# A change to a kernel

A Trainium2 kernel in Tile. Each change is traced through the code before it is run; then its result is given, and at the end why.

## The inputs

From the reference program:

~~~python
D_MODEL = 1024
BATCH = 1
SEQ = 512
DEPTH = 1
GRID_W = 64
CTX_LEN = 256
N_ADA = 6
DIFF_HEADS = 8
DIFF_DH = 64
Q_W = 2 * DIFF_HEADS * DIFF_DH
K_W = 2 * DIFF_HEADS * DIFF_DH
V_W = DIFF_HEADS * 2 * DIFF_DH
ATTN_OUT = V_W
Q_BLK = 128
ROPE_BASE = 10000.0
SGU_CHUNK = 128
SGU_GROUPS = 8
SGU_W = 1024
SGU_GROUP_W = SGU_W // SGU_GROUPS
Z_W = 2 * SGU_W
GATE_W = 2 * D_MODEL
IN_W = Q_W + K_W + V_W + Z_W + GATE_W
PEER_HEADS = 8
PEER_N_KEYS = 128
PEER_N_EXPERTS = PEER_N_KEYS * PEER_N_KEYS
PEER_TOPK = 16
PEER_PK_DIM = 128
PEER_Q_DIM = 2 * PEER_PK_DIM
PEER_BLK = 128
RMS_EPS = 1e-6
DEPTH_2 = 2
N_MIXERS = 2
RWKV_HEAD = 64
RWKV_HEADS = D_MODEL // RWKV_HEAD
DECAY_LORA = 64
AAA_LORA = 64
MV_LORA = 32
GATE_LORA = 160
GN_EPS = 64e-5
N_RWKV_BRANCHES = 6
ATT_HEADS = 16
QK_HEAD = 64
V_HEAD = 64
Q_LORA = 256
KV_LORA = 128
IDX_HEADS = 8
IDX_DIM = 64
TOPK_MAX = 256
Q_BLOCK = 128
DSA_IN = Q_LORA + KV_LORA + IDX_DIM + IDX_HEADS
REL_BUCKETS = 32
REL_MAX_DIST = 128
def setup_inputs(seed=0):
    out = dict(first_inputs(seed))
    for name, value in second_inputs(seed + 1).items():
        if name != "x":
            out[name + "_2"] = value
    return out
def setup_inputs(seed=0):
    import zlib
    import numpy as np
    out = dict(_drawn_inputs(seed))
    spreads = {}
    factors = {'g_pre_mix': 4.968,
     'g_post_mix': 6.045,
     'g_post_ffn': 8.0,
     'b_gate': 8.0,
     'lambda_q1': 4.087,
     'lambda_q2': 8.0,
     'lambda_k2': 3.921,
     'subln_g': 7.364,
     'sgu_ln_g': 7.849,
     'sgu_ln_b': 7.892,
     'sgu_b': 7.763,
     'rwkv_w1_2': 5.348,
     'rwkv_w2_2': 5.242,
     'rwkv_a0_2': 5.475,
     'rwkv_k_k_2': 8.0,
     'rwkv_k_a_2': 5.014,
     'rwkv_lnx_g_2': 8.0,
     'rwkv_lnx_b_2': 8.0,
     'dsa_q_norm_g_2': 8.0,
     'dsa_kv_norm_g_2': 8.0,
     'dsa_kidx_g_2': 8.0,
     'dsa_kidx_b_2': 8.0,
     'ffn_conv_b_2': 5.959}
    for name, (base, spread) in spreads.items():
        noise = np.random.default_rng([zlib.crc32(name.encode()), seed]).standard_normal(out[name].shape)
        drawn = base * np.exp(spread * noise) if base else spread * noise
        out[name] = __import__('jax').numpy.asarray(drawn.astype(out[name].dtype))
    for name, factor in factors.items():
        out[name] = (out[name] * factor).astype(out[name].dtype)
    return out
~~~

## The kernel

This version passes the check below. Parts that the changes do not touch are left out, as marked.

~~~python
import math
from contextlib import ExitStack
import numpy as np
import concourse.bass as bass
import concourse.tile as tile
from concourse import mybir
F32 = mybir.dt.float32
F32R = mybir.dt.float32r
BF16 = mybir.dt.bfloat16
U32 = mybir.dt.uint32
AF = mybir.ActivationFunctionType
OP = mybir.AluOpType
# ... lines 13 to 214 left out
class Builder:
# ... lines 216 to 226 left out
    def split(self, src, hi, lo, he="act", le="dve"):
# ... lines 228 to 234 left out
        (nc.vector if le == "dve" else nc.gpsimd).tensor_tensor(lo, src, hi.bitcast(F32), op=OP.subtract)
# ... lines 236 to 392 left out
    def phase_in(self, cx):
# ... lines 394 to 400 left out
        with ExitStack() as c:
            sp = c.enter_context(self.pool(name="in_s", bufs=1))
            wp = c.enter_context(self.pool(name="in_w", bufs=3))
# ... lines 404 to 463 left out
        def context():
            for k in range(KT):
# ... lines 466 to 473 left out
                yield
        return context()
    def ada_rest(self, ctx):
# ... lines 477 to 489 left out
        yield
        for i in range(32):
# ... lines 492 to 494 left out
            yield
# ... lines 496 to 500 left out
        yield
# ... lines 502 to 513 left out
    def phase_proj(self, ctx):
# ... lines 515 to 521 left out
        with ExitStack() as c:
            tp = c.enter_context(self.pool(name="sg_t", bufs=2))
            pp = c.enter_context(self.pool(name="sg_p", bufs=2, space=PSUM))
            with ExitStack() as cz:
# ... lines 526 to 534 left out
                bg, cx = self.context
                for half in range(2):
                    slabs = [ws.get(), ws.get()]
                    for t in range(4):
# ... lines 539 to 541 left out
                        next(bg, None)
# ... lines 543 to 578 left out
            bg = self.ada_rest(c)
            for i in range(8):
                slab = ws.get()
                for m in range(2):
# ... lines 583 to 585 left out
                    next(bg, None)
                    if j % 2:
                        next(bg, None)
# ... lines 589 to 595 left out
            for i in range(4):
                slab = ws.get()
                for m in range(2):
# ... lines 599 to 601 left out
                    next(bg, None)
                    next(bg, None)
# ... lines 604 to 606 left out
            for _ in bg:
                pass
# ... lines 609 to 883 left out
    def to_t(self, tiles, scale, bias, hi, lo, tp):
        nc = self.nc
        for k in range(KT):
# ... lines 887 to 889 left out
            if scale is None:
                self.split(px, hi[:, k], lo[:, k])
            else:
                h = tp.tile([128, 512], F32, name="mga", tag="mga")
                nc.vector.tensor_scalar(h, px, scale[:, k:k + 1], bias[:, k:k + 1], op0=OP.mult, op1=OP.add)
                self.split(h, hi[:, k], lo[:, k], "act", "pool" if k % 2 else "dve")
    def phase_peer(self):
# ... lines 897 to 901 left out
        with ExitStack() as c:
# ... lines 903 to 962 left out
            def between():
                nonlocal spent, n
                n += 1
                while spent < total * (n - 24) / (8 * len(EARLY) - 24):
                    d = next(work, None)
# ... lines 968 to 978 left out
            for _ in work:
                pass
# ... lines 981 to 1088 left out
    def route(self, ctx, val, idx, ss, iota, pp):
# ... lines 1090 to 1098 left out
        def choose(t):
# ... lines 1100 to 1106 left out
            yield 0.6
            for h in range(8):
# ... lines 1109 to 1117 left out
                yield 2.0
# ... lines 1119 to 1127 left out
            yield 1.0
# ... lines 1129 to 1132 left out
            yield 0.6
# ... lines 1134 to 1136 left out
            for a in range(2):
                for h in range(0, 8, 2):
# ... lines 1139 to 1145 left out
                    yield 1.2
            for p in pend:
                reduce(*p)
            yield 1.2
# ... lines 1150 to 1155 left out
            yield 0.5
# ... lines 1157 to 1161 left out
                blocks[q // 8] = gp.tile([128, 128, 32], F32, name="gs", tag="gs")
            gs = blocks[q // 8]
            pg = pp.tile([128, 4, 128], F32, name="psc", tag="psc")
            for r in range(4):
                nc.tensor.matmul(pg[:, r], ob[:, r], oa[:, r], start=True, stop=True)
            nc.scalar.copy(gs[:, :, q % 8 * 4:q % 8 * 4 + 4].rearrange("p i t -> p t i"), pg)
            if q % 8 == 7:
                nc.sync.dma_start(out=self.d_g[q // 8], in_=blocks.pop(q // 8))
        def spread(q):
            tt = tts[q // 32]
            k = q % 32 * 4
            oa = op_.tile([128, 4, 128], F32, name="oa", tag="oa")
            ob = op_.tile([128, 4, 128], F32, name="ob", tag="ob")
            V.tensor_tensor(oa, iota.unsqueeze(1).to_broadcast([128, 4, 128]), tt[:, 0, k:k + 4].unsqueeze(2).to_broadcast([128, 4, 128]), op=OP.is_equal)
            for r in range(4):
                V.tensor_scalar(ob[:, r], iota, tt[:, 1, k + r:k + r + 1], tt[:, 2, k + r:k + r + 1], op0=OP.is_equal, op1=OP.mult)
            queue.append((q, oa, ob))
            if len(queue) > 2:
                place()
        def steps():
            yield from choose(0)
            for t in range(4):
                nxt = choose(t + 1) if t < 3 else iter(())
                debt = 0.0
                for q in range(32 * t, 32 * t + 32):
                    spread(q)
                    yield 1.65
                    debt += choice / 30
                    while debt > 0:
                        d = next(nxt, None)
                        if d is None:
                            break
                        debt -= d
                        yield d
                yield from nxt
            while queue:
                place()
                yield 0.9
        choice = 0.6 + 16.0 + 1.6 + 8 * 1.2 + 1.2 + 0.5
        return steps(), 4 * choice + 128 * 1.65 + 1.8
    def phase_rwkv(self, d_src, d_dst):
        nc, A = self.nc, self.A
        dt = self.dram.tile
        self.d_r = dt([8, 128, 512], F32, name="d_r")
        self.d_p = dt([8, 128, 520], F32, name="d_p")
        self.d_pi = dt([8, 128, 512], F32, name="d_pi")
        self.d_a = dt([8, 128, 512], F32, name="d_a")
        self.d_gt = dt([4, 128, 1024], F32, name="d_gt")
        self.d_rv = dt([4, 128, 1024], F32, name="d_rv")
        self.d_l1 = dt([8, 128, 8, 128], F32, name="d_l1")
        self.d_l2 = dt([8, 128, 8, 128], F32, name="d_l2")
        self.d_bk = dt([8, 128, 8, 128], F32, name="d_bk")
        self.d_rt = dt([8, 128, 8, 64], F32, name="d_rt")
        self.d_u = dt([16, 8, 64, 64], F32, name="d_u")
        self.d_y = dt([16, 8, 64, 64], F32, name="d_y")
        with ExitStack() as c:
            rp = c.enter_context(self.pool("rw_c"))
            rwc = rp.tile([128, A["rwc"].shape[1]], F32, name="rwc")
            nc.sync.dma_start(out=rwc, in_=A["rwc"])
            pc = rp.tile([128, 8, 8], F32, name="pc")
            bon = rp.tile([128, 4, 16], F32, name="bon")
            with ExitStack() as c2:
                self.acc_pool(c2)
                self.rwkv_prep(c2, rwc, pc, bon)
            self.right.close()
            with ExitStack() as c2:
                self.acc_pool(c2, 2)
                self.rwkv_chain(c2, rwc, pc, bon, d_src, d_dst)
    def rwkv_prep(self, c, rwc, pc, bon):
        nc, A, ws = self.nc, self.A, self.ws
        V, G, S_ = nc.vector, nc.gpsimd, nc.scalar
        mask = rwc[:, 0:128].rearrange("p (a t) -> p a t", a=2)
        bo = rwc[:, 384:512]
        acc = lambda: self.acc.tile([128, 512], F32, name="acc", tag="acc")
        sp = c.enter_context(self.pool("rg_s"))
        oka = sp.tile([128, 8], F32, name="oka")
        mixall = self.cols[:, COLS["mix0"][0]:COLS["mix5"][1]].rearrange("p (a k) -> p a k", a=6)
        V.tensor_scalar(oka, self.colv("k_a"), -1.0, 1.0, op0=OP.mult, op1=OP.add)
        xp = c.enter_context(self.pool("rg_x", 8))
        for t in range(2, 4):
# ... lines 1242 to 1249 stand in the diff
                    h = xp.tile([128, 512], F32R, name="xmh", tag="xmh")
                    l = xp.tile([128, 512], F32R, name="xml", tag="xml")
                    f = tmp(k)
                    fs.append(f)
                    V.scalar_tensor_tensor(f, xx[:, k], mixall[:, i, k:k + 1], xT[:, k], op0=OP.mult, op1=OP.add)
                    S_.copy(h, f)
                    out.append((h, l))
# ... lines 1257 to 1262 stand in the diff
            l = slab[1].rearrange("p (k c) -> p k c", k=KT)
            cs = slice(m * 128, m * 128 + 128)
            for k in range(KT):
                self.mm3(ps, (h[:, k, cs], l[:, k, cs]), x[k], first and k == 0, last and k == KT - 1)
        with ExitStack() as c2:
            lp = c2.enter_context(self.pool("rl_s"))
            lt = c2.enter_context(self.pool("rl_t", 2))
            e0 = lp.tile([128, 520], F32, name="e0")
# ... lines 1271 to 1277 stand in the diff
            gl = lp.tile([128, 2, 512], F32R, name="gl")
            slab = ws.get()
            ps = acc()
            gt(slab, 0, mixed(3, in_w), ps, True, False)
            gt(slab, 1, mixed(4, in_w), ps, False, True)
            x = mixed(5, in_w)
            u = lt.tile([128, 512], F32, name="lu", tag="lu")
            S_.activation(u[0:64], ps[0:64], AF.Tanh)
            S_.copy(u[64:128], ps[64:128])
            self.split(u, uh, ul)
            slab = ws.get()
# ... lines 1289 to 1304 stand in the diff
                    o = lt.tile([128, 512], F32, name="lo", tag="P" if j % 2 else "lo")
                    S_.activation(o, ps, AF.Sigmoid, bias=self.colv("a0")[:, j - 8:j - 7])
                    S_.dma_start(out=self.d_a[j - 8], in_=o)
            slab = ws.get()
            for t in range(4):
                for half in range(2):
                    o = lt.tile([128, 512], F32, name="go", tag="P" if half else "lo")
                    ps = acc()
                    for m in range(2):
                        cs = slice(m * 1024 + half * 512, m * 1024 + half * 512 + 512)
                        ts_ = slice(t * 128, t * 128 + 128)
                        self.mm3(ps, (gh[:, m, ts_], gl[:, m, ts_]), (slab[0][:, cs], slab[1][:, cs]), m == 0, m == 1)
                    S_.copy(o, ps)
                    S_.dma_start(out=self.d_gt[t, :, half * 512:half * 512 + 512], in_=o)
            def products(j):
                wp = lt.tile([128, 8, 65], F32, name="wp", tag="lu")
                G.memset(wp[:, :, 0:1], 0.0)
                S_.activation(wp[:, :, 1:65], wsig[:, j].rearrange("p (c t) -> p c t", c=8), AF.Exp, scale=-math.exp(-0.5))
                P = lt.tile([128, 8, 65], F32, name="P", tag="P")
                V.tensor_tensor_scan(P.rearrange("p c t -> p (c t)"), wp.rearrange("p c t -> p (c t)"), e0, 0.0, op0=OP.mult, op1=OP.add)
                nc.sync.dma_start(out=self.d_p[j], in_=P.rearrange("p c t -> p (c t)"))
                G.tensor_scalar(pc[:, j], P[:, :, 64], 1.0, 0.0, op0=OP.mult, op1=OP.add)
                Pi = wsig[:, j]
                V.reciprocal(Pi.rearrange("p (c t) -> p c t", c=8), P[:, :, 1:65])
                nc.sync.dma_start(out=self.d_pi[j], in_=Pi)
            ws.lo_eng = "pool"
            for q in range(4):
                slab = ws.get()
                for m in range(2):
                    products(2 * q + m)
# ... lines 1335 to 1341 stand in the diff
        halves = ((0, slice(0, 64)), (1, slice(64, 128)))
        c8 = lambda a: a.rearrange("p (c t) -> p c t", c=8)
        with ExitStack() as c2:
            lp = c2.enter_context(self.pool("rp_l", 2))
            bp = c2.enter_context(self.pool("rp_b"))
            pp = c2.enter_context(self.pool("rp_p", 2, space=PSUM))
            ar = bp.tile([128, 2, 2, 8, 64], F32, name="ar")
            G.memset(ar, 0.0)
            st = {}
            def front(j):
                r = lp.tile([128, 512], F32, name="rj", tag="rj")
                a = bp.tile([128, 512], F32, name="aj", tag="aj")
                P = lp.tile([128, 8, 65], F32, name="P", tag="P")
                Pi = lp.tile([128, 8, 64], F32, name="Pi", tag="Pi")
                nc.sync.dma_start(out=P.rearrange("p c t -> p (c t)"), in_=self.d_p[j])
                nc.sync.dma_start(out=r, in_=self.d_r[j])
                nc.sync.dma_start(out=Pi.rearrange("p c t -> p (c t)"), in_=self.d_pi[j])
                nc.sync.dma_start(out=a, in_=self.d_a[j])
                st[j] = [r, a, P, Pi]
            f2 = lambda a: a.rearrange("p a t -> p (a t)")
            def scores(j):
                bk = st[j][4]
                la = bp.tile([128, 8, 2, 64], F32, name="la", tag="la")
                l2 = bp.tile([128, 8, 2, 64], F32, name="l2", tag="l2")
                st[j] += [la, l2]
                for q in range(4):
                    ps = pp.tile([128, 512], F32, name="rps", tag="rps")
                    for i in range(2):
                        for hp in range(2):
                            nc.tensor.matmul(ps[:, i * 256 + hp * 128:i * 256 + hp * 128 + 128], f2(bk[:, 2 * q + i, hp:hp + 2]),
                                             ar[:, hp, :, 2 * q + i], start=True, stop=True)
                    pv = ps.rearrange("p (x a t) -> p x a t", x=4, a=2)
                    for a_, dst in ((0, la), (1, l2)):
                        V.tensor_tensor(dst[:, 2 * q:2 * q + 2].rearrange("p c h t -> p (c h) t"), pv[:, :, a_],
                                        mask[:, a_].unsqueeze(1).to_broadcast([128, 4, 64]), op=OP.mult)
            def spill(j):
                r, a, P, Pi, bk, la, l2 = st.pop(j)
                bkn = bp.tile([128, 8, 2, 64], F32, name="bkn", tag="bkn")
                for hp, rs in halves:
                    pt = pp.tile([128, 8, 64], F32, name="rpt", tag="rpt")
                    for i in range(8):
                        nc.tensor.transpose(pt[:, i], f2(bk[rs, i, hp:hp + 2]), self.ident[rs, rs])
                    S_.copy(bkn[:, :, hp], pt)
                    if hp == 0:
                        yield
                pb = acc()
                for t in range(4):
                    nc.tensor.matmul(pb[:, 2 * t:2 * t + 2], r[:, t * 128:t * 128 + 128], bo[:, 0:128:64], start=True, stop=True)
                S_.copy(bon[:, :, 2 * j:2 * j + 2], pb[:, 0:8].rearrange("p (t h) -> p t h", h=2))
                for hp, rs in halves:
                    nc.sync.dma_start(out=self.d_u[2 * j + hp].rearrange("c s t -> s c t"), in_=la[rs, :, hp])
                    ro = halves[1 - hp][1]
                    nc.sync.dma_start(out=self.d_l1[j, ro, :, 64 * hp:64 * hp + 64], in_=la[ro, :, hp])
                for d, t in ((self.d_l2, l2), (self.d_bk, bkn)):
                    nc.sync.dma_start(out=d[j].rearrange("p c x -> p (c x)"), in_=t.rearrange("p c h t -> p (c h t)"))
            front(0)
            for j in range(9):
                if j < 8:
                    if j % 2 == 0:
                        slab = ws.get()
                    r, a, P, Pi = st[j]
                    psk = acc()
                    gt(slab, j % 2, x, psk)
                    if j == 7:
                        x = mixed(2, lambda k: xx[:, k])
                    sq = bp.tile([128, 512], F32, name="sq", tag="sq")
                    kcol = self.colv("k_k")[:, j:j + 1]
                    S_.activation(sq, psk, AF.Square, scale=kcol)
                    kk = bp.tile([128, 512], F32, name="kk", tag="kk")
                    S_.activation(kk, psk, AF.Copy, scale=kcol)
                    f = bp.tile([128, 512], F32, name="f", tag="f")
                    G.tensor_scalar(f, a, self.colv("k_a")[:, j:j + 1], oka[:, j:j + 1], op0=OP.mult, op1=OP.add)
                if j > 0:
                    scores(j - 1)
                if j < 8:
                    pn = acc()
                    for t in range(4):
                        nc.tensor.matmul(pn[:, 2 * t:2 * t + 2], sq[:, t * 128:t * 128 + 128], bo[:, 0:128:64], start=True, stop=True)
                    rn = lp.tile([128, 8], F32, name="rn", tag="rn")
                    S_.activation(rn, pn[:, 0:8], AF.Sqrt)
# ... lines 1422 to 1424 left out
                if j > 0:
                    sp_ = spill(j - 1)
                    next(sp_)
# ... lines 1428 to 1431 left out
                if j > 0:
                    next(sp_, None)
                if j < 8:
# ... lines 1435 to 1441 left out
                    for hp, rs in halves:
                        V.scalar_tensor_tensor(ar[rs, hp, 0], c8(kk)[rs], -1.0, P[rs, :, 0:64], op0=OP.mult, op1=OP.mult)
                        nc.sync.dma_start(out=self.d_l1[j, rs, :, 64 * hp:64 * hp + 64], in_=ar[rs, hp, 0])
                    for hp, rs in halves:
                        G.tensor_tensor(ar[rs, hp, 1], c8(r)[rs], P[rs, :, 1:65], op=OP.mult)
# ... lines 1447 to 1451 left out
        with ExitStack() as c2:
# ... lines 1453 to 1456 left out
            tmp = bp.tile([128, 4 * 225], F32, name="tmp")
# ... lines 1458 to 1460 left out
            def solve():
                G.memset(Y, 0.0)
                G.memset(Y[:, 0:4096:65], 1.0)
                for s in range(14, -1, -1):
                    n = 15 - s
                    pr = tmp[:, 0:4 * n * n].rearrange("p (b t u) -> p b t u", b=4, t=n)
# ... lines 1467 to 1487 left out
    def rwkv_chain(self, c, rwc, pc, bon, d_src, d_dst):
# ... lines 1489 to 1530 left out
        def levels(ci):
# ... lines 1532 to 1543 left out
            for q in range(2):
# ... lines 1545 to 1548 left out
                yield 1
            for q in range(2):
                S_.copy(T2[:, cs[q]], mm(UM, W, q))
                yield 1
            for q in range(2):
                p = mm(Y, T2, q)
                yield 1
# ... lines 1556 to 1558 left out
                yield 1
            for q in range(2):
                S_.copy(T2[:, cs[q]], mm(U, W, q))
                yield 1
            for q in range(2):
                p = mm(T2, Y, q)
                V.tensor_tensor(Y[:, cs[q]], Y[:, cs[q]], p, op=OP.add)
                yield 1
        def read(ci, d, pY):
            L1, L2, BK, RT, R1, R2 = d
            ts_ = slice(64 * (ci % 2), 64 * (ci % 2) + 64)
            for q in range(4):
# ... lines 1571 to 1575 left out
                yield 1
        def output(t, pY):
# ... lines 1578 to 1595 left out
            for i in range(2):
# ... lines 1597 to 1600 left out
                yield 0
                yield 0
            for i in range(2):
                V.tensor_reduce(s[:, 1, h8[i]], hv(sq[:, e[i]]), axis=AX.X, op=OP.add)
                S_.activation(s[:, 1, h8[i]], s[:, 1, h8[i]], AF.Sqrt, bias=egn, scale=1.0 / 64)
                yield 0
            for i in range(2):
                V.reciprocal(s[:, 2, h8[i]], s[:, 1, h8[i]])
                V.tensor_tensor(hv(y[:, e[i]]), hv(y[:, e[i]]), bc(s[:, 2, h8[i]]), op=OP.mult)
                yield 0
            for i in range(2):
                V.tensor_tensor(y[:, e[i]], y[:, e[i]], g[:, e[i]], op=OP.mult)
                yield 0
                V.tensor_tensor(y[:, e[i]], y[:, e[i]], v[:, e[i]], op=OP.add)
                yield 0
            if t == 0:
                slabs.extend(ws.get() for _ in range(4))
            oh = op_.tile([128, 8, 128], F32R, name="ohh", tag="ohh")
            ol = op_.tile([128, 8, 128], F32R, name="ohl", tag="ohl")
            for q in range(2):
# ... lines 1621 to 1625 left out
                yield 1
            pos = [self.acc.tile([128, 512], F32, name="acc", tag="acc") for _ in range(2)]
            for kh, half in ((0, 0), (0, 1), (1, 0), (1, 1)):
                for k in range(4 * kh, 4 * kh + 4):
                    w = [a.rearrange("p (k c) -> p k c", k=4)[:, k % 4] for a in slabs[2 * half + kh]]
                    self.mm3(pos[half], (oh[:, k], ol[:, k]), w, k == 0, k == KT - 1)
                    if k % 2:
                        yield 1
# ... lines 1634 to 1638 left out
            yield 0
            yield from self.ln_tile(op_, x, lg, lb)
            nc.sync.dma_start(out=d_dst[t], in_=x)
        def work(gens, n):
            while gens and n > 0:
                g = gens.pop(0)
                v = next(g, None)
# ... lines 1646 to 1656 left out
        for _ in levels(0):
            pass
        first = ws.ng
        bg = []
        for ci in range(8):
# ... lines 1662 to 1668 left out
            bg = lv + bg
# ... lines 1670 to 1679 left out
            work(bg, ns)
# ... lines 1681 to 1685 left out
            work(bg, ns)
# ... lines 1687 to 1702 left out
            bg.insert(0, rd)
            must = lv + [rd]
            while any(g in bg for g in must):
                work(bg, 1)
            if ci % 2:
                bg.append(output(ci // 2, pY))
        while bg:
            work(bg, 1)
        ws.ahead = 2
    def ln_tile(self, sp, x, lg, lb):
# ... lines 1713 to 1719 left out
        yield 0
        for i in range(2):
            e = slice(512 * i, 512 * i + 512)
            nc.vector.tensor_scalar(x[:, e], x[:, e], mv[:, 0:1], rs, op0=OP.subtract, op1=OP.mult)
            yield 0
            nc.vector.tensor_tensor(x[:, e], x[:, e], lg[:, e], op=OP.mult)
            nc.gpsimd.tensor_tensor(x[:, e], x[:, e], lb[:, e], op=OP.add)
            yield 0
# ... lines 1728 to 1774 left out
    def phase_ffn(self, i, d_src, d_dst):
        nc, tc, A, ws = self.nc, self.tc, self.A, self.ws
        V = nc.vector
        with ExitStack() as c:
# ... lines 1779 to 1817 left out
            for g in range(3):
                for _ in range((4, 8, 2)[g]):
# ... lines 1820 to 1837 left out
    def phase_dsa(self, d_src, d_dst):
# ... lines 1839 to 1847 left out
        with ExitStack() as c:
# ... lines 1849 to 1854 left out
            with ExitStack() as c1:
# ... lines 1856 to 1952 left out
                def select():
                    for i in range(1, 4):
# ... lines 1955 to 1965 left out
                        yield
                    for i in range(1, 4):
# ... lines 1968 to 1971 left out
                        for r in range(16):
# ... lines 1973 to 1975 left out
                            yield
                        V.tensor_tensor(wk, wk, sc, op=OP.is_equal)
                        V.tensor_scalar(negm[i], wk, -1.0e30, None, op0=OP.mult)
                        yield
                bg = select()
                for _ in range(3):
                    next(bg)
                w = ws.get()
                for j in range(8):
                    proj_t(w, j, d_q, 1024, 0.125)
                    for _ in range(3):
                        next(bg, None)
                w = ws.get()
                for j in range(8):
                    proj_t(w, j, d_k, 0)
                    for _ in range(3):
                        next(bg, None)
# ... lines 1993 to 1999 left out
                for _ in bg:
                    pass
# ... lines 2002 to 2079 left out
~~~

## The check

Each version is built for the chip and then run in the instruction-level simulator with its race detector on. The run must end, and the outputs must be finite and agree with the reference within bounds. A version can fail by a data race, a semaphore race, a deadlock, NaN or inf, wrong values, a read of memory that it has not written, or a refusal by the build. The simulator fills memory that was never written with NaN and refuses most reads of bytes that still belong to an earlier tile. Tile gives a tile its slot at its first write; tiles of one tag take their slots in the order in which the code first writes them, while other ready work may be reordered; a deadlock over slots is found when the kernel is built.

## Change 1, to the kernel above

~~~diff
--- before.py
+++ after.py
@@ -1242,8 +1242,7 @@
             self.shift_turn(t)
         self.late.close()
         xT, xx = self.xT, self.xx
-        def mixed(i, tmp):
-            out = []
+        def mixing(i, tmp, out):
             fs = []
             for k in range(KT + 1):
                 if k < KT:
@@ -1257,6 +1256,11 @@
                 if k > 0:
                     h, l = out[k - 1]
                     (V if k % 3 == 0 else G).tensor_tensor(l, fs[k - 1], h.bitcast(F32), op=OP.subtract)
+                yield
+        def mixed(i, tmp):
+            out = []
+            for _ in mixing(i, tmp, out):
+                pass
             return out
         def gt(slab, m, x, ps, first=True, last=True):
             h = slab[0].rearrange("p (k c) -> p k c", k=KT)
@@ -1271,7 +1275,6 @@
             nc.sync.dma_start(out=e0, in_=A["rwe"])
             wsig = lp.tile([128, 8, 512], F32, name="wsig")
             in_w = lambda k: wsig[:, k]
-            in_t = lambda k: lt.tile([128, 512], F32, name="xm", tag="P" if k % 2 else "lo")
             uh = lp.tile([128, 512], F32R, name="uh")
             ul = lp.tile([128, 512], F32R, name="ul")
             gh = lp.tile([128, 2, 512], F32R, name="gh")
@@ -1289,16 +1292,18 @@
             for m in range(2):
                 ps = acc()
                 gt(slab, m, x, ps)
-                if m:
-                    x = mixed(0, in_w)
                 u = lt.tile([128, 512], F32, name="lu", tag="lu")
                 S_.activation(u, ps, AF.Sigmoid)
                 self.split(u, gh[:, m], gl[:, m])
             slab = ws.get()
+            x = []
+            bg = mixing(0, in_w, x)
             for j in range(16):
                 ps = acc()
                 cs = slice(j * 128, j * 128 + 128)
                 self.mm3(ps, (slab[0][:, cs], slab[1][:, cs]), (uh, ul), True, True)
+                if j > 6:
+                    next(bg, None)
                 if j < 8:
                     S_.activation(wsig[:, j], ps, AF.Sigmoid, bias=self.colv("w0")[:, j:j + 1])
                 else:
@@ -1335,7 +1340,7 @@
                     ps = acc()
                     gt(slab, m, x, ps)
                     if q == 3 and m:
-                        x = mixed(1, in_t)
+                        x = mixed(1, in_w)
                     o = lt.tile([128, 512], F32, name="lo", tag="lo")
                     S_.copy(o, ps)
                     S_.dma_start(out=self.d_r[2 * q + m], in_=o)
~~~

### Trace

1. The diff, hunk by hunk.
 - Hunk 1: `mixed(i, tmp)` becomes a generator `mixing(i, tmp, out)`. It touches xp tags `xmh`/`xml` (8 slots each) and the scratch returned by `tmp(k)`.
 - Hunk 2: adds one `yield` per trip of `range(KT + 1)`, and a wrapper `mixed` that drains the generator.
 - Hunk 3: removes `in_t`, which used lt tags `P` and `lo`.
 - Hunk 4: removes `x = mixed(0, in_w)` ahead of the j loop. It adds `x = []`, `bg = mixing(0, in_w, x)` and `next(bg, None)` for j > 6. Scratch is `wsig[:, k]`.
 - Hunk 5: `mixed(1, in_t)` becomes `mixed(1, in_w)`, again with scratch in `wsig`.

2. Does the wrapper still give the same lists? KT is 1024/128 = 8, as the code's 8-slab tiles `[128, 8, 512]` agree. The body runs for k = 0..8. Trips 0..7 append `(h, l)`, and trips 1..8 write `l` for k-1. The `for _ in mixing(...)` loop drains all nine, so `mixed` returns eight complete pairs. The last `l` comes from trip 8, which ends at the ninth yield. This closes.

3. Does the spread generator finish before `x` is read? `if j > 6` holds for j = 7..15, which is nine trips. At j = 7, k = 0 writes `f0`, `h0`. At j = 11, k = 4 writes `f4`, `h4` and then `l3`. At j = 14, k = 7 writes `f7`, `h7`, `l6`. At j = 15, k = 8 writes only `l7`. The next reader is `gt(slab, m, x, ps)` in the q loop, which comes after the gate loop. All eight pairs are therefore written, under the same list object `x`. No unwritten read arises here.

4. Can the xp slots deadlock? Eight `xmh` and eight `xml` tiles are held by `x = mixed(5, in_w)`. Their last readers are the two `gt(slab, m, x, ps)` calls for m = 0 and 1, both written before `x = []`. The new `h0` is first written at j = 7, behind those matmuls. The split of `u` and the mm3 calls at j use `uh`/`ul` and not these slots. A ninth tile of a tag only waits on a matmul that is already issued. No cycle is formed.

5. What does `wsig` hold when the generator writes it? In the j loop, `S_.activation(wsig[:, j], ps, AF.Sigmoid, bias=self.colv("w0")[:, j:j + 1])` runs for j = 0..7. These are the decay gates. Their reader is in `products(j)`: `S_.activation(wp[:, :, 1:65], wsig[:, j]..., AF.Exp, scale=-math.exp(-0.5))`, called as `products(2 * q + m)` in the later q loop. The contents must survive from the j loop to the q loop.

6. The loop by hand, with the new call in place.
 - j = 0..6: `wsig[:, 0]` to `wsig[:, 6]` receive sigmoids, and the generator is idle.
 - j = 7: `next(bg, None)` comes first. It runs k = 0 and writes `f = wsig[:, 0]` through `V.scalar_tensor_tensor(f, xx[:, k], ..., xT[:, k], ...)`. The sigmoid of j = 0 is gone. The sigmoid of j = 7 is then written to `wsig[:, 7]`.
 - j = 8: k = 1 overwrites `wsig[:, 1]`.
 - j = 11: k = 4 overwrites `wsig[:, 4]`.
 - j = 14: k = 7 overwrites `wsig[:, 7]`.
 After the loop all eight blocks hold the interpolated activations. Nothing writes sigmoids there again before `products(0)`. Before the change, `mixed(0, in_w)` filled `wsig` first and the sigmoids replaced the scratch afterwards. The new order is the reverse.

7. Is this a race? Both writes and the read go through one tile. Each overlap is a WAW or RAW dependency in program order, and Tile orders it. There is no race, only a deterministic loss of the gates.

8. What do the lost gates do to the numbers? With sigmoids, each factor is exp(-0.6065·s) with s in (0, 1), so it lies between 0.545 and 1. Now s is `xT + mix·xx`, a signed and unbounded activation. Where it is negative the factor exceeds 1, for example exp(0.6065·2) = 3.4. `V.tensor_tensor_scan` multiplies 64 of these per chunk, and `P[:, :, 64]` goes to `pc`. The chain carries state over eight chunks, 512 steps. A channel whose mean is -0.3 gains 0.6065·0.3·512 = 93 in the exponent, beyond fp32's limit near 88. Even with mean zero and unit spread, the exponent spreads by about 0.6065·√512 = 13.7. The largest of 1024 channels then comes near 45.

9. Does a later line meet that growth? `output` reduces a tile `sq` into `s[:, 1, ...]`, takes `AF.Sqrt` and then `V.reciprocal`. If `sq` holds squares of y, as its name and the normalisation suggest, a value above about e^44 overflows to inf there. A state past e^88 gives inf in the matmuls. The exact lines of the chain and the distribution of `xT` are left out. Overflow is therefore likely but not proved. The fallback is finite values that are grossly wrong.

10. Hunk 5: does `mixed(1, in_w)` damage anything live? It runs at q = 3, m = 1, after `products(7)`. By then each `wsig[:, j]` has been read by Exp, rewritten as `Pi` by `V.reciprocal`, and sent out by `nc.sync.dma_start(out=self.d_pi[j], in_=Pi)`. Tile makes the overwrite of `wsig[:, k]` wait for that DMA's completion. The later `front` reads Pi from `d_pi`, not from `wsig`. The scratch is safe there.

11. Are the operands legal? `wsig[:, k]` is [128, 512] F32 in SBUF and was already the scratch of `mixed(5, in_w)`. Removing `in_t` adds no space. The subtract still pairs SBUF tiles that both start at partition 0. GpSimd touches no PSUM. No refusal by the build is found.

12. Weighing. The certain fault is step 6: all eight decay blocks are overwritten before `products` reads them, on every schedule. It raises no race, stall or unwritten read. How it shows depends on magnitude. A recurrence meant to decay now grows over 512 steps, and inf on the way would be met before any comparison of outputs. The forecast is overflow to inf or NaN, with finite wrong values as the close second.

Verdict before the run: it produces NaN or inf (chance of passing: 2 in 100).

### Result

The version produced NaN or inf.

~~~text
NonfiniteError: P_18272 has 5 nan elements, 0.48828125%
~~~

## Trying a fix

Step 6 found the fault: `mixing(0, in_w, x)` overwrites the gates in `wsig` before `products` reads them. The 5 NaN elements in `P_18272`, 0.48828125% or 5 of 1024, likely show the growth of step 8. Each scratch block must be finished with before its sigmoid is written.

~~~diff
--- before.py
+++ after.py
@@ -1299,10 +1299,10 @@
             x = []
             bg = mixing(0, in_w, x)
+            next(bg)
             for j in range(16):
                 ps = acc()
                 cs = slice(j * 128, j * 128 + 128)
                 self.mm3(ps, (slab[0][:, cs], slab[1][:, cs]), (uh, ul), True, True)
-                if j > 6:
-                    next(bg, None)
+                next(bg, None)
                 if j < 8:
                     S_.activation(wsig[:, j], ps, AF.Sigmoid, bias=self.colv("w0")[:, j:j + 1])
~~~

Trip 0 runs before the loop, and iteration j runs trip j + 1, which takes the last read of `wsig[:, j]` before the sigmoid replaces it. Trip 8 falls at j = 7, so all eight pairs exist and all eight gates survive until `products`. No tile is added, and the `xmh` and `xml` slots wait only on earlier matmuls. The remaining risk is a fault in left-out code or around `mixed(1, in_w)`, which looks small. Chance of passing: 92 in 100.

The patched version passed the check.

The run confirms that the eight gates survive once each scratch block is released before its sigmoid; the patched version was not run on a chip. This cures the fault and keeps the spread. It gives up the trips at j = 8 to 15, so mixing now ends at j = 7. "must be finished with before its sigmoid is written" holds only for scratch in `wsig`; separate scratch, such as the removed `in_t`, avoids the conflict too. `mixed(1, in_w)` was not tested alone.

## Why change 1 failed

The rule comes from the code: `wsig` must keep the gates from the sigmoids until `products` reads them. Before the change, `mixed(0, in_w)` ran first, and the sigmoids replaced scratch that was no longer needed.

Growth alone gives inf. A likely source of the NaN is the scan in `products`. A 64-step product overflows fp32 when the mean of one channel's 64 values in a chunk is below about -2.29 (88.7 / 64 / 0.6065). The zero set by `G.memset(wp[:, :, 0:1], 0.0)` at the next chunk then makes inf × 0, which is NaN.

A chip would be harmed too, since the ordered program itself feeds wrong values to Exp.

The trace in hindsight. The forecast was right. Steps 5 and 6 decided it, and both hold. Steps 8 and 9 looked for overflow over the 512 steps of the chain and in the squares of `output`; step 9 rested on left-out lines and a guess about `sq`. The message names a P tile, and its 1024 elements fit the [128, 8] read `P[:, :, 64]` that feeds `pc`. This points instead to `products`, where 64 factors and the zero that starts the next chunk suffice. Step 12's "A recurrence meant to decay now grows over 512 steps" names a later site that the run likely did not reach. The result settles the doubt between overflow and finite wrong values. The patched version keeps `mixed(1, in_w)`, so its pass agrees with step 10's finding that this use is safe.

To carry over. When a scratch-filling routine is spread over a loop, list what the scratch buffer already holds at each trip and who reads it later. An overwrite that was harmless before the loop's results were stored destroys them once it comes after.
